# A change to a kernel

A Trainium2 kernel in raw Bass. Each change is traced through the code before it is run; then its result is given, and at the end why.

## The inputs

From the reference program:

~~~python
D_MODEL = 1024
BATCH = 1
SEQ = 256
DEPTH = 2
N_MIXERS = 2
N_CONV_LAYERS = (DEPTH + 1) // 2
N_SSD_LAYERS = DEPTH // 2
RMS_EPS = 1e-6
FFN_RESIDUAL_WEIGHT = 0.5
D_FF = 2816
SC_WIDTH = 3
SSD_EXPAND = 2
D_INNER = SSD_EXPAND * D_MODEL
SSD_HEAD_DIM = 64
SSD_HEADS = D_INNER // SSD_HEAD_DIM
SSD_GROUPS = 8
SSD_HPG = SSD_HEADS // SSD_GROUPS
D_STATE = 128
SSD_CONV_WIDTH = 4
SSD_CONV_DIM = D_INNER + 2 * SSD_GROUPS * D_STATE
SSD_IN_DIM = D_INNER + SSD_CONV_DIM + SSD_HEADS
SSD_CHUNK = 128
N_MEM = 256
XA_HEADS = 4
XA_HEAD_DIM = D_MODEL // XA_HEADS
kernel_name = "hybrid_shortconv_ssd_macaron_memxattn"
~~~

The reference program's inputs, by name, type and shape:

~~~text
x: float32 [1, 256, 1024]
mem: float32 [1, 256, 1024]
ffn_norm: float32 [2, 2, 1024]
ffn_w_gate_up: float32 [2, 2, 1024, 5632]
ffn_w_down: float32 [2, 2, 2816, 1024]
mix_norm: float32 [2, 1024]
conv_w_in: float32 [1, 1024, 3072]
conv_kernel: float32 [1, 3, 1024]
conv_w_out: float32 [1, 1024, 1024]
ssd_w_in: float32 [1, 1024, 6176]
ssd_conv_kernel: float32 [1, 4, 4096]
ssd_conv_bias: float32 [1, 4096]
ssd_dt_bias: float32 [1, 32]
ssd_a_log: float32 [1, 32]
ssd_d_skip: float32 [1, 32]
ssd_gate_norm: float32 [1, 2048]
ssd_w_out: float32 [1, 2048, 1024]
xa_norm: float32 [2, 1024]
xa_mem_norm: float32 [2, 1024]
xa_w_q: float32 [2, 1024, 1024]
xa_w_kv: float32 [2, 1024, 2048]
xa_w_o: float32 [2, 1024, 1024]
final_norm: float32 [1024]
~~~

## The kernel

This version passes the check below. Parts that the changes do not touch are left out, as marked.

~~~python
from contextlib import ExitStack
import numpy as np
import concourse.bass as bass
from concourse import mybir
F32 = mybir.dt.float32
F32R = mybir.dt.float32r
ALU = mybir.AluOpType
ACT = mybir.ActivationFunctionType
AX = mybir.AxisListType
P = 128
SEQ = 256
D_MODEL = 1024
KT = D_MODEL // P
D_FF = 2816
FT = D_FF // P
# ... lines 16 to 18 left out
GROUPS = 8
HPG = 4
HD = 64
SSD_HEADS = GROUPS * HPG
CHUNK = 128
D_INNER = SSD_HEADS * HD
# ... lines 25 to 31 stand in the diff
AHEAD = 3
N_NORMS = 11
C_GAIN = 0
C_EYE = C_GAIN + N_NORMS * KT
C_CONVK = C_EYE + P
C_SSDK = C_CONVK + KT * 3
C_SSDB = C_SSDK + 32 * 4
C_GATE = C_SSDB + 32
C_DTB = C_GATE + IT
# ... lines 41 to 54 stand in the diff
LAST_NORM = 8
def plan():
    first, uses, n, used = {}, {}, 0, [0] * 4
# ... lines 58 to 64 stand in the diff
    return first, uses, n
def trunk(nc, x_t, mem_t, small, w_gu, w_down, w_conv_in, w_conv_out, w_z, w_xbc, w_dt, w_ssd_out,
          w_q, w_k, w_v, w_o, out_t):
    first, uses, n_units = plan()
    width = []
    for _, units, w in PHASES:
        width += [w] * units
    with ExitStack() as ctx:
        def sb(name, shape, dt=F32):
            return ctx.enter_context(nc.sbuf_tensor(name, shape, dt))
        def sb_at(name, shape, dt=F32):
# ... lines 76 to 79 left out
        def sem(name):
            return ctx.enter_context(nc.semaphore(name))
        x = sb("x", [P, KT, SEQ])
        h = sb("h", [P, 2, KT, SEQ], F32R)
        h_hi, h_lo = h[:, 0], h[:, 1]
        a, a_hi_at = sb_at("a", [P, 2, FT, SEQ], F32R)
        a_hi, a_lo, a_lo_at = a[:, 0], a[:, 1], a_hi_at + 4 * FT * SEQ
        raw = sb("raw", [P, SLOTS, DOWN_W])
        w_hi, w_hi_at = zip(*(sb_at(f"w_hi{s}", [P, DOWN_W], F32R) for s in range(SLOTS)))
        w_lo, w_lo_at = zip(*(sb_at(f"w_lo{s}", [P, DOWN_W], F32R) for s in range(SLOTS)))
# ... lines 90 to 96 left out
        decay = nc.alloc_sbuf_tensor_at("decay", [P, GROUPS, 2, HPG * CHUNK], F32, offset=mark + (-mark) % 32)
# ... lines 98 to 100 left out
        def over(name, shape, dt=F32):
            t = nc.alloc_sbuf_tensor_at(name, shape, dt, offset=at[0])
            at[0] += 4 * int(np.prod(shape[1:]))
            return t
# ... lines 105 to 115 stand in the diff
        t1, t2, gate = ([t[:, i] for i in range(2)] for t in (t1_all, t2_all, gate_all))
        padded = sb("padded", [P, 4 + SEQ])
        acc = [sb(f"acc{i}", [P, SEQ]) for i in range(2)]
        corr = [sb(f"corr{i}", [P, SEQ]) for i in range(2)]
# ... lines 120 to 127 left out
        xn = sb("xn", [P, 2, GW])
        xd = sb("xd", [P, 2, GW])
        normed = [t[:, i] for t in (t1_all, t2_all, gate_all, xd) for i in range(2)]
        y_off, xs = t1
        y = [t2_all, sb("y1", [P, 2, GW])]
        sq_y, zs = sq[2], gate_all
        mem_sq, mem_ssq = acc
        var_y, rms_y = sb("var_y", [P, 2]), sb("rms_y", [P, 2])
        rms_n, rms_mem_n, var_n, root_n, sum_y, root_y = (
# ... lines 137 to 149 stand in the diff
        unit_done = sem("unit_done")
        evac = [sem(f"evac{b}") for b in range(4)]
        corr_ready, t_ready = sem("corr_ready"), sem("t_ready")
        silu_ready = sem("silu_ready")
        ahi_ready, a_ready = sem("ahi_ready"), sem("a_ready")
        x_ready = sem("x_ready")
        hhi_ready, h_ready = sem("hhi_ready"), sem("h_ready")
        sq_ready, ssq_step, mem_step = sem("sq_ready"), sem("ssq_step"), sem("mem_step")
        ss_done, rms_n_ready, spread_done, rms_ready = (sem(n) for n in ("ss_done", "rms_n_ready", "spread_done", "rms_ready"))
        consts = sem("consts")
        ones_set, pads_set = sem("ones_set"), sem("pads_set")
        dve_step, act_step, pool_step = sem("dve_step"), sem("act_step"), sem("pool_step")
        mem_hi, mem_lo = sem("mem_hi"), sem("mem_lo")
        kv_hi, k_ready = sem("kv_hi"), sem("k_ready")
# ... lines 164 to 175 stand in the diff
        y_done, yo_done, zs_ready, y_ready, ysq_ready, yn_ready = (
            sem(n) for n in ("y_done", "yo_done", "zs_ready", "y_ready", "ysq_ready", "yn_ready"))
        yt_done, yhi_ready, yt_ready = sem("yt_done"), sem("yhi_ready"), sem("yt_ready")
        out_ready, out_landed = sem("out_ready"), sem("out_landed")
        def at_least(eng, s, value):
            if isinstance(value, int) and value <= 0:
                return
            eng.wait_ge(s, value)
        def gain(b, k):
            return cst[:, C_GAIN + b * KT + k:C_GAIN + b * KT + k + 1]
        def col(c0, i):
            return cst[:, c0 + i:c0 + i + 1]
# ... lines 188 to 190 left out
        CONV_A, Q_A = FT, {0: FT + KT, 1: 3 * FT + 2 * KT}
        X_COUNT = {n: KT * i for i, n in enumerate(("down0", "conv_out", "o0", "down1", "down2", "o1", "down3"))}
        pair_first, pair_count = {}, 0
        for name, units, _ in PHASES:
# ... lines 195 to 200 stand in the diff
        def x_signal(phase, k):
            if phase in X_COUNT:
                return x_ready, X_COUNT[phase] + k + 1
            b, use = bank_use(phase, k)
# ... lines 205 to 214 stand in the diff
        @block.sync
        def _(sp):
            sp.dma_start(cst[:, 0:C_CONVK], small[:, 0:C_CONVK]).then_inc(gain_in, 16)
            def load(n, src, i=0):
                at_least(sp, lo_ready, n - SLOTS + 1 + SLOTS * i)
                sp.dma_start(raw[:, n % SLOTS, 0:width[n]], src).then_inc(landed[n % SLOTS], 16)
            def load_x(c):
                sp.dma_start(x[:, 2 * c:2 * c + 2, :], x_t[:, 2 * c:2 * c + 2, :]).then_inc(x_in[c], 16)
            def load_phase(name, w, units):
# ... lines 224 to 231 left out
                if name == "gu0":
                    sp.dma_start(cst[:, C_CONVK:C_ALL], small[:, C_CONVK:C_ALL]).then_inc(cst_in, 16)
                    sp.dma_start(mem[:, :, :], mem_t).then_inc(mem_in, 16)
# ... lines 235 to 237 left out
                else:
                    with sp.Fori(1, units // SLOTS) as i:
                        for s in range(SLOTS):
                            load(n0 + s, w[bass.ds(i * SLOTS + s, 1)].rearrange("a p n -> p (a n)"), i)
# ... lines 242 to 255 stand in the diff
            sp.wait_ge(out_landed, 16 * KT)
        @block.scalar
        def _(act):
            def copy(out, in_, scale=1.0):
                return nc.scalar.activation(out, in_, ACT.Copy, scale=scale)
            def split(n, i=0):
                if n >= n_units:
                    return
                s = n % SLOTS
                act.wait_ge(landed[s], 16 * (n // SLOTS + 1) + 16 * i)
                at_least(act, unit_done, n - SLOTS + 1 + SLOTS * i)
                copy(w_hi[s][:, 0:width[n]], raw[:, s, 0:width[n]]).then_inc(hi_ready, 1)
# ... lines 268 to 292 left out
            def corr_copy(b, k, n, i=0):
                act.wait_ge(unit_done, n + 1 + 4 * i)
                copy(corr[k % 2][:, :], bank[b][:, SEQ:]).then_inc(corr_ready, 1)
# ... lines 296 to 354 left out
            def attention(layer):
                n0 = first[f"q{layer}"]
                for s in range(24):
# ... lines 358 to 365 left out
                    for h in range(HEADS):
                        if s == 11 + 2 * h:
                            act.wait_ge(max_ready, HEADS * layer + h + 1)
                            for tt in range(2):
                                nc.scalar.activation(probs[h][:, tt, :], bank[5][:, tt * 256:tt * 256 + 256], ACT.Exp,
                                                     bias=neg_mx[:, tt:tt + 1], accum_out=tot[:, tt:tt + 1]).then_inc(exp_ready, 1)
# ... lines 372 to 394 left out
            def new_mem(layer, k):
                copy(mn_hi[:, k, :], mem[:, k, :], gain(NORM_MEM + layer, k)).then_inc(mem_hi, 1)
            def pt_part(layer, h):
                act.wait_ge(pt_done, HEADS * layer + h + 1)
                at_least(act, o_done, HEADS * layer + h)
                copy(pt_hi[:, :, :], bank[6][:, 0:512].rearrange("p (a n) -> p a n", a=2)).then_inc(pthi_ready, 1)
# ... lines 401 to 421 stand in the diff
                        nc.scalar.activation(d["e"][:, :, :], d["abs"][:, :, :], ACT.Exp, scale=-1.0).then_inc(dt_e, 1)
# ... lines 423 to 447 stand in the diff
                    if t < SSD_UNITS:
                        split(nx + t + AHEAD)
                    g = G - 4
                    if 0 <= g < GROUPS and q == 1:
                        act.wait_ge(yt_done, g + 1)
                        for u in range(2):
                            j = 2 * g + u
                            copy(a_hi[:, j, :], bank[5][:, u * SEQ:u * SEQ + SEQ], col(C_GATE, j)).then_inc(yhi_ready, 1)
# ... lines 456 to 463 left out
                    if 0 <= g < GROUPS and q == 2:
                        act.wait_ge(state_done, g + 1)
                        at_least(act, yo_done, g)
                        copy(state, bank[4][:, 0:GW]).then_inc(st_ready, 1)
                    g = G - 1
                    if 0 <= g < GROUPS:
                        if q == 1:
                            act.wait_ge(cb_done, 2 * g + 2)
                            at_least(act, state_done, g - 1)
                            copy(b_nat[g % 2], bank[6][:, 256:384]).then_inc(bn_ready, 1)
                        if q == 2:
# ... lines 475 to 485 stand in the diff
                        if q == 1:
                            at_least(act, y_ready, g)
                            nc.scalar.activation(zs[:, :, :], z[:, :, g * GW:g * GW + GW], ACT.Silu).then_inc(zs_ready, 1)
                    g = G - 3
# ... lines 490 to 521 left out
                    square(0, k)
                split(n)
            for k in range(6, KT):
                square(0, k)
# ... lines 526 to 533 stand in the diff
            ssd()
            attention(1)
            ffn(3)
        @block.vector
        def _(dve):
            chain = [0]
            def step(ins):
                chain[0] += 1
                ins.then_inc(dve_step, 1)
                dve.wait_ge(dve_step, chain[0])
            def tt(out, a, b, op=ALU.mult):
                return nc.vector.tensor_tensor(out, a, b, op)
            def stt(out, a, scalar, b, op0=ALU.mult, op1=ALU.mult):
                return nc.vector.scalar_tensor_tensor(out=out, in0=a, scalar=scalar, in1=b, op0=op0, op1=op1)
            def rest_of(lo, value, hi):
                return tt(lo, value, hi.bitcast(F32), ALU.subtract)
            def split(n, i=0):
                if n >= n_units:
                    return
                s = n % SLOTS
                dve.wait_ge(hi_ready, n + 1 + SLOTS * i)
                rest_of(w_lo[s][:, 0:width[n]], raw[:, s, 0:width[n]], w_hi[s][:, 0:width[n]]).then_inc(lo_ready, 1)
# ... lines 556 to 734 left out
                project_out(f"o{layer}", 1, 4, None)
            def mem_rest(layer, k):
                dve.wait_ge(mem_hi, KT * layer + k + 1)
                stt(mn_lo[:, k, :], mem[:, k, :], gain(NORM_MEM + layer, k), mn_hi[:, k, :].bitcast(F32),
# ... lines 739 to 750 stand in the diff
                step(stt(d["c"][:, :, :], d["u"][:, :, :], -1.0, d["e"][:, :, :], op0=ALU.add, op1=ALU.subtract))
                step(nc.vector.reciprocal(d["inv"][:, :, :], d["u"][:, :, :]))
                step(tt(d["c"][:, :, :], d["c"][:, :, :], d["inv"][:, :, :]))
                dve.wait_ge(dt_ln, 1)
# ... lines 755 to 791 stand in the diff
                    g = G - 4
                    if 0 <= g < GROUPS and q == 1:
                        dve.wait_ge(yhi_ready, 2 * g + 2)
                        for u in range(2):
                            j = 2 * g + u
                            stt(a_lo[:, j, :], bank[5][:, u * SEQ:u * SEQ + SEQ], col(C_GATE, j),
                                a_hi[:, j, :].bitcast(F32), op1=ALU.subtract).then_inc(yt_ready, 1)
# ... lines 799 to 825 left out
                    if 0 <= g < GROUPS and q == 2:
                        dve.wait_ge(xd_ready, g + 1)
                        at_least(dve, yt_done, g - 1)
                        dve.wait_ge(y_done, g + 1)
                        tt(y[g % 2][:, :, :], bank[7][:, :].rearrange("p (a n) -> p a n", a=2), xd[:, :, :], ALU.add).then_inc(y_added, 1)
# ... lines 831 to 846 stand in the diff
                            tt(xs.rearrange("p (r n) -> p r n", r=HPG),
                               xn[:, 0, :].rearrange("p (r n) -> p r n", r=HPG), heads_over(dsd, g)).then_inc(xs_ready, 1)
                for k in range(KT):
                    dve.wait_ge(unit_done, nx + SSD_UNITS + k + 1)
                    b, use = bank_use("ssd_out", k)
                    tt(x[:, k, :], bank[b][:, k // 4 * SEQ:k // 4 * SEQ + SEQ], x[:, k, :], ALU.add).then_inc(evac[b], 1)
# ... lines 853 to 920 left out
                def step(ins, done=pool_step):
                    ins.then_inc(done, 1)
                    if done is pool_step:
                        chain[0] += 1
                        pool.wait_ge(pool_step, chain[0])
# ... lines 926 to 962 left out
        def _(pe):
            def mm(out, lhs, rhs, start, stop, check=False):
                return nc.tensor.matmul(out, lhs, rhs, start=start, stop=stop, skip_group_check=check)
            def three(out, lh, ll, rh, rl, start, stop, check=False):
                mm(out, lh, rh, start, False, check)
                mm(out, lh, rl, False, False, check)
                return mm(out, ll, rh, False, stop, check)
# ... lines 970 to 974 left out
            def unit(n, out, blocks, k0, r, start, stop, i=0, ready=None, check=False, part=None):
                s = n % SLOTS
                pe.wait_ge(lo_ready, n + 1 + SLOTS * i)
                for k in part or range(blocks):
                    if ready:
                        pe.wait_ge(ready[0], ready[1] + k0 + k + 1)
                    w = slice(k * P, k * P + P)
                    ins = three(out[:, 0:SEQ], w_hi[s][:, w], w_lo[s][:, w], r[:, 0, k0 + k, :], r[:, 1, k0 + k, :],
                                start and k == 0, stop and k == blocks - 1, check)
                if k == blocks - 1:
                    ins.then_inc(unit_done, 1)
            def pair_unit(n, out, blocks, k0, r, start, stop, i=0, ready=None, part=None):
                s = n % SLOTS
                pe.wait_ge(lo_ready, n + 1 + SLOTS * i)
                for k in part or range(blocks):
                    if ready:
                        pe.wait_ge(ready[0], ready[1] + k0 + k + 1)
                    w = slice(k * P, k * P + P)
                    ins = pairs(out, w_hi[s][:, w], w_lo[s][:, w], r[:, :, k0 + k, :], start and k == 0, stop and k == blocks - 1)
                if k == blocks - 1:
                    ins.then_inc(unit_done, 1)
# ... lines 996 to 1004 left out
            def norm_sums(b):
                at_least(pe, rms_ready, SS_INDEX[b])
                if b == "mem":
                    pe.wait_ge(mem_step, 2 * KT + 2)
                    terms = [mem_ssq]
                else:
                    pe.wait_ge(ssq_step, ADDS * (b + 1))
                    pe.wait_ge(sq_ready, KT * (b + 1))
                    terms = [ssq, sq[(KT - 1) % 3]]
                for t in range(2):
                    for i, term in enumerate(terms):
                        ins = mm(bank[4][:, 256 + 2 * t:258 + 2 * t], term[:, t * P:t * P + P], ones[:, 0:2], i == 0, i == len(terms) - 1)
                ins.then_inc(ss_done, 1)
            def norm_spread(b):
                pe.wait_ge(rms_n_ready, SS_INDEX[b] + 1)
                source = rms_mem_n if b == "mem" else rms_n
                for t in range(2):
                    ins = nc.tensor.transpose(bank[4][:, t * P:t * P + P], source[:, t:t + 1].broadcast_to((P, P)), cst[:, C_EYE:C_EYE + P])
                ins.then_inc(spread_done, 1)
            def free(phase, t, banks=4, i=0):
                b, use = bank_use(phase, t, banks)
                at_least(pe, evac[b], use + i)
                return bank[b]
# ... lines 1028 to 1077 left out
            def natural_unit(n, outs, k0, l_hi, l_lo, start, stop, ready=None):
                s = n % SLOTS
                pe.wait_ge(lo_ready, n + 1)
                for k in range(4):
                    if ready:
                        pe.wait_ge(ready[0], ready[1] + k0 + k + 1)
                    w = slice(k * 256, k * 256 + 256)
                    for t in range(2):
                        lt = slice(t * P, t * P + P)
                        ins = three(outs[t][:, 0:256], l_hi[:, k0 + k, lt], l_lo[:, k0 + k, lt], w_hi[s][:, w], w_lo[s][:, w],
                                    start and k == 0, stop and k == 3)
                ins.then_inc(unit_done, 1)
            def attention(layer):
# ... lines 1091 to 1093 left out
                for s in range(KT, 24):
                    if s < 2 * KT:
                        t = s - KT
                        unit(n0 + s, free(f"k{layer}", t), KT, 0, mn, True, True,
                             ready=(mem_lo, KT * layer) if t == 0 else None)
                    else:
                        c, u = divmod(s - 2 * KT, 2)
                        if u == 0:
                            outs = [free(f"v{layer}", 2 * c + t) for t in range(2)]
# ... lines 1103 to 1122 left out
            def output_tile(layer, t, k0, k1):
# ... lines 1124 to 1132 left out
                                k == 0, k == KT - 1)
                if k1 == KT:
                    ins.then_inc(unit_done, 1)
            def wait_v(layer, h):
# ... lines 1137 to 1189 stand in the diff
                        unit(nx + t, half(out, k), KT, 0, a, k < 4, False,
                             ready=(yt_ready, 0) if k == 0 else None, check=True)
# ... lines 1192 to 1201 stand in the diff
                        ins.then_inc(cb_done, 1)
                        nc.tensor.transpose(bank[6][:, 256:384], act_xbc[0][:, 0:P], cst[:, C_EYE:C_EYE + P]).then_inc(cb_done, 1)
                    g = G - 4
                    if 0 <= g < GROUPS and q == 0:
                        pe.wait_ge(yn_ready, 2 * g + 2)
                        pe.wait_ge(xn_ready, min(g + 3, GROUPS))
                        pe.wait_ge(xd_ready, min(g + 3, GROUPS))
# ... lines 1209 to 1214 left out
                    if 0 <= g < GROUPS and q == 1:
# ... lines 1216 to 1222 left out
                        for c in range(2):
                            for r in range(HPG):
                                mc = slice(c * 512 + r * P, c * 512 + r * P + P)
                                xc = slice(r * HD, r * HD + HD)
                                ins = mm(bank[7][:, c * GW + r * HD:c * GW + r * HD + HD], m[g % 2][:, mc], xn[:, c, xc], True, True)
                        ins.then_inc(y_done, 1)
                    if 0 <= g < GROUPS and q == 3:
                        pe.wait_ge(st_ready, g + 1)
                        mm(bank[4][:, 256:512], c_t[g % 3][:, P:2 * P], state, True, True).then_inc(yo_done, 1)
# ... lines 1232 to 1239 stand in the diff
                                ins = nc.tensor.transpose(bank[5][:, c * 256 + u * P:c * 256 + u * P + P],
                                                          act_xbc[2 + u][:, c * P:c * P + P], cst[:, C_EYE:C_EYE + P])
                        ins.then_inc(xt_done, 1)
                for k in range(KT):
                    out = bank[k] if k < 4 else free("ssd_out", k)
                    unit(nx + SSD_UNITS + k, half(out, k), KT, KT, a, False, True,
                         ready=(yt_ready, 0) if k == 0 else None, check=True)
# ... lines 1247 to 1251 left out
            for t in range(KT):
                pair_unit(first["conv_out"] + t, free("conv_out", t), KT, 0, a, True, True,
                     ready=(a_ready, CONV_A) if t == 0 else None)
# ... lines 1255 to 1262 left out
def _units(w):
    k, m = w.shape
    return w.reshape(k // P, P, m // P, P).transpose(2, 1, 0, 3).reshape(m // P, P, k)
def _halves(w, parts):
    u = _units(w)
    m, _, k = u.shape
    return u.reshape(m, P, parts, k // parts).transpose(0, 2, 1, 3).reshape(m * parts, P, k // parts)
# ... lines 1270 to 1275 stand in the diff
    return np.broadcast_to(v.reshape(1, -1), (P, v.size))
def kernel(**inputs):
    import concourse.bacc as bacc
    from concourse.bass_utils import run_bass_kernel_spmd
# ... lines 1280 to 1282 left out
    ssd_in = t["ssd_w_in"][0]
    xbc = ssd_in[:, D_INNER:D_INNER + 4096].reshape(D_MODEL, 32, P)
    order = [i for g in range(GROUPS) for i in (16 + g, 24 + g, 2 * g, 2 * g + 1)]
    ones = np.ones((P, P), np.float32)
    upper = np.triu(ones)
    gains = [t["ffn_norm"][0, 0], t["mix_norm"][0], t["xa_norm"][0], t["ffn_norm"][0, 1], t["ffn_norm"][1, 0],
             t["mix_norm"][1], t["xa_norm"][1], t["ffn_norm"][1, 1], t["final_norm"], t["xa_mem_norm"][0], t["xa_mem_norm"][1]]
    small = np.concatenate([
        *[_tiles(g) for g in gains], np.eye(P, dtype=np.float32),
        t["conv_kernel"][0].reshape(3, KT, P).transpose(2, 1, 0).reshape(P, KT * 3),
        t["ssd_conv_kernel"][0].reshape(4, 32, P)[:, order].transpose(2, 1, 0).reshape(P, 128),
# ... lines 1294 to 1300 stand in the diff
        "small": small,
        "w_gu": np.stack([_units(w) for w in gu]),
# ... lines 1303 to 1311 stand in the diff
        "w_v": np.stack([_natural(w[:, D_MODEL:]) for w in t["xa_w_kv"]]),
        "w_o": np.stack([_units(w) for w in t["xa_w_o"]]),
    }
    arrays = {k: np.ascontiguousarray(v) for k, v in arrays.items()}
# ... lines 1316 to 1321 left out
~~~

## The check

Each version is built for the chip and then run in the instruction-level simulator with its race detector on. The run must end, and the outputs must be finite and agree with the reference within bounds. A version can fail by a data race, a semaphore race, a deadlock, NaN or inf, wrong values, a read of memory that it has not written, or a refusal by the build. The simulator fills memory that was never written with NaN and refuses most reads of bytes that still belong to an earlier tile.

## Change 1, to the kernel above

~~~diff
--- before.py
+++ after.py
@@ -25,7 +25,6 @@
 IT = D_INNER // P
 GW = D_INNER // GROUPS
 EPS = 1e-6
-MASKED = -1e30
 UNIT_W = KT * P
 DOWN_W = FT // 2 * P
 SLOTS = 4
@@ -41,14 +40,14 @@
 C_ALOG = C_DTB + SSD_HEADS
 C_DSKIP = C_ALOG + SSD_HEADS
 C_TRI = C_DSKIP + SSD_HEADS
-C_MASK = C_TRI + P
-C_ALL = C_MASK + P
+C_PICK = C_TRI + P
+C_ALL = C_PICK + SSD_HEADS
 NORM_MIX0, NORM_XA0, NORM_MIX1, NORM_XA1, NORM_FINAL, NORM_MEM = 1, 2, 5, 6, 8, 9
 PHASES = [
     ("gu0", 44, UNIT_W), ("down0", 16, DOWN_W), ("conv_in", 24, UNIT_W), ("conv_out", 8, UNIT_W),
     ("q0", 8, UNIT_W), ("k0", 8, UNIT_W), ("v0", 8, UNIT_W), ("o0", 8, UNIT_W),
     ("gu1", 44, UNIT_W), ("down1", 16, DOWN_W), ("gu2", 44, UNIT_W), ("down2", 16, DOWN_W),
-    ("z", 16, UNIT_W), ("xbc", 32, UNIT_W), ("ssd_out", 16, UNIT_W),
+    ("dt", 1, UNIT_W), ("z", 16, UNIT_W), ("xbc", 32, UNIT_W), ("ssd_out", 16, UNIT_W),
     ("q1", 8, UNIT_W), ("k1", 8, UNIT_W), ("v1", 8, UNIT_W), ("o1", 8, UNIT_W),
     ("gu3", 44, UNIT_W), ("down3", 16, DOWN_W),
 ]
@@ -58,7 +57,7 @@
     for name, units, _ in PHASES:
         first[name], uses[name] = n, list(used)
         n += units
-        tiles = units // 2 if name[:4] == "down" or name == "ssd_out" else units
+        tiles = units // 2 if name[:4] == "down" or name in ("z", "ssd_out") else units if units > 1 else 0
         banks = 2 if name[:4] == "down" else 4
         for b in range(banks):
             used[b] += tiles // banks
@@ -105,11 +104,12 @@
         probs_all = nc.alloc_sbuf_tensor_at("probs", [P, HEADS, 2, N_MEM], F32, offset=at[0])
         probs = [probs_all[:, h] for h in range(HEADS)]
         m = over("m", [P, 2 * HPG * CHUNK])
-        wdt = over("wdt", [P, KT, SSD_HEADS])
+        rows = over("rows", [P, SEQ], F32R)
+        cb = over("cb", [P, SEQ])
         assert at[0] <= nc.sbuf_base
         cst = sb("cst", [P, C_ALL])
         ones = sb("ones", [P, P])
-        eye_r, mask_r = (sb(n, [P, P], F32R) for n in ("eye_r", "mask_r"))
+        pick = sb("pick", [P, SSD_HEADS], F32R)
         ssq, sq = sb("ssq", [P, SEQ]), [sb(f"sq{i}", [P, SEQ]) for i in range(3)]
         rms, rms_k, rms_mem = sb("rms", [P, SEQ]), sb("rms_k", [P, SEQ]), sb("rms_mem", [P, SEQ])
         t1_all, t2_all, gate_all = (sb(n, [P, 2, SEQ]) for n in ("t1", "t2", "gate"))
@@ -137,13 +137,14 @@
             sb(n, [P, 2]) for n in ("rms_n", "rms_mem_n", "var_n", "root_n", "sum_y", "root_y"))
         H = SSD_HEADS
         d = {n: sb("dt_" + n, [P, 2, H]) for n in ("sp", "nacum")}
-        for i, n in enumerate(("x", "abs", "e", "u", "ln", "c", "inv", "da")):
+        for i, n in enumerate(("x", "abs", "e", "u", "ln", "c", "inv")):
             c0 = UNIT_W + SEQ + i % 2 * 2 * H
             d[n] = raw[:, i // 2, c0:c0 + 2 * H].rearrange("p (c h) -> p c h", c=2)
         a_exp, e_acum, dsd, rest = (sb(n, [P, H]) for n in ("a_exp", "e_acum", "dsd", "rest"))
+        da = corr[1][:, :].rearrange("p (c h) -> p c h", c=2)
         tri = cst[:, C_TRI:C_TRI + P]
         bank = [ctx.enter_context(nc.psum_tensor(f"bank{i}", [P, 512], F32)) for i in range(8)]
-        mem_in, gain_in, cst_in, dt_in = sem("mem_in"), sem("gain_in"), sem("cst_in"), sem("dt_in")
+        mem_in, gain_in, cst_in = sem("mem_in"), sem("gain_in"), sem("cst_in")
         x_in = [sem(f"x_in{c}") for c in range(KT // 2)]
         landed = [sem(f"landed{s}") for s in range(SLOTS)]
         hi_ready, lo_ready = sem("hi_ready"), sem("lo_ready")
@@ -164,12 +165,14 @@
         s_done, max_ready, exp_ready, probs_ready = sem("s_done"), sem("max_ready"), sem("exp_ready"), sem("probs_ready")
         pt_done, pthi_ready, pt_ready = sem("pt_done"), sem("pthi_ready"), sem("pt_ready")
         o_done, ohi_ready, o_ready = sem("o_done"), sem("ohi_ready"), sem("o_ready")
-        dt_done, dt_x, dt_e, dt_u, dt_ln, dt_a = (sem(n) for n in ("dt_done", "dt_x", "dt_e", "dt_u", "dt_ln", "dt_a"))
+        dt_sum, dt_done, dt_x, dt_e, dt_u, dt_ln = (sem(n) for n in ("dt_sum", "dt_done", "dt_x", "dt_e", "dt_u", "dt_ln"))
         da_ready = sem("da_ready")
         acum_done, acum_ready, acum_exp, dsd_ready = sem("acum_done"), sem("acum_ready"), sem("acum_exp"), sem("dsd_ready")
-        l_done, decay_ready = sem("l_done"), sem("decay_ready")
-        normed_ready, conv_begun, xbc_ready, y_added = (sem(n) for n in ("normed_ready", "conv_begun", "xbc_ready", "y_added"))
-        cb_done, bn_ready, m_ready = sem("cb_done"), sem("bn_ready"), sem("m_ready")
+        row_hi, row_rest, row_lo, rows_ready = (sem(n) for n in ("row_hi", "row_rest", "row_lo", "rows_ready"))
+        l_done, diff_ready, decay_ready = sem("l_done"), sem("diff_ready"), sem("decay_ready")
+        normed_ready, nhi_ready, nh_ready = sem("normed_ready"), sem("nhi_ready"), sem("nh_ready")
+        conv_begun, xbc_ready, y_added = (sem(n) for n in ("conv_begun", "xbc_ready", "y_added"))
+        cb_done, cb_ready, bn_ready, m_ready = sem("cb_done"), sem("cb_ready"), sem("bn_ready"), sem("m_ready")
         xt_done, xn_ready, xd_ready, xs_ready = sem("xt_done"), sem("xn_ready"), sem("xd_ready"), sem("xs_ready")
         state_done, st_ready = sem("state_done"), sem("st_ready")
         yoff_ready, ysum_ready, rmsy_ready = sem("yoff_ready"), sem("ysum_ready"), sem("rmsy_ready")
@@ -195,6 +198,9 @@
             if name in X_COUNT or name[:2] == "gu":
                 pair_first[name] = pair_count
                 pair_count += KT if name in X_COUNT else units
+            if name == "down2":
+                pair_first["dt"] = pair_count
+                pair_count += 1
         OUT_NORM = {"down0": 1, "conv_out": 2, "o0": 3, "down1": 4, "down2": 5, "ssd_out": 6, "o1": 7, "down3": 8}
         SS_INDEX = {0: 0, "mem": 1, 1: 2, 2: 3, 3: 4, 4: 5, 5: 6, 6: 7, 7: 8, 8: 9}
         ADDS = KT - 2
@@ -205,10 +211,11 @@
             return evac[b], use + 1
         def a_out(k):
             return mem[:, k, :]
-        H_FIRST = [KT * (b + (b > NORM_MIX1)) for b in range(LAST_NORM)]
-        H_EXTRA = KT * (NORM_MIX1 + 1)
+        H_FIRST = [KT * b for b in range(LAST_NORM)]
+        H_NORMED = 8
+        PAIRS = GROUPS * HPG // 2
         def decays_by(s):
-            return 0 if s < 4 else min(14, (s - 3) * 14 // 12)
+            return 0 if s < 5 else min(PAIRS, s - 4 if s < 12 else 2 * s - 15)
         SSD_STEPS = 4 * (GROUPS + 3) + 2
         SSD_UNITS = 4 * GROUPS + KT
         block = ctx.enter_context(nc.Block())
@@ -242,14 +249,14 @@
             sources = {"gu": w_gu, "down": w_down, "q": w_q, "k": w_k, "v": w_v, "o": w_o}
             whole = {"conv_in": w_conv_in, "conv_out": w_conv_out, "z": w_z, "xbc": w_xbc, "ssd_out": w_ssd_out}
             for name, units, _ in PHASES:
-                if name in whole:
+                if name == "dt":
+                    load(first["dt"], w_dt[0])
+                elif name in whole:
                     load_phase(name, whole[name], units)
                 else:
                     load_phase(name, sources[name[:-1]][int(name[-1])], units)
                 if name == "ssd_out":
                     sp.dma_start(mem[:, :, :], mem_t).then_inc(mem_in, 16)
-                if name == "down1":
-                    sp.dma_start(wdt[:, :, :], w_dt).then_inc(dt_in, 16)
             for k in range(KT):
                 sp.wait_ge(out_ready, k + 1)
                 sp.dma_start(out_t[:, k, :], a_out(k)).then_inc(out_landed, 16)
@@ -401,21 +408,26 @@
             def o_part(layer, h):
                 act.wait_ge(o_done, HEADS * layer + h + 1)
                 copy(a_hi[:, 2 * h:2 * h + 2, :], bank[7][:, 0:512].rearrange("p (a n) -> p a n", a=2)).then_inc(ohi_ready, 1)
-            def decays(l):
-                g, c = l // 2, l % 2
-                act.wait_ge(l_done, l + 1)
-                for r in range(HPG):
-                    hd = g * HPG + r
-                    ins = nc.scalar.activation(decay[:, g, c, r * P:r * P + P], bank[5 + l % 2][:, r * P:r * P + P],
-                                               ACT.Exp, bias=d["nacum"][:, c, hd:hd + 1])
-                ins.then_inc(decay_ready, 1)
+            def decays(j):
+                g, r = j // 2, j % 2 * 2
+                act.wait_ge(diff_ready, j + 1)
+                pair = decay[:, g, :, r * P:r * P + 2 * P]
+                nc.scalar.activation(pair, pair, ACT.Exp).then_inc(decay_ready, 1)
+            def evict_z(c):
+                act.wait_ge(unit_done, first["z"] + 4 * c + 4)
+                for tt in range(2):
+                    b = 2 * (c % 2) + tt
+                    copy(z[:, tt, c * 512:c * 512 + 512], bank[b][:, :], rms_n[:, tt:tt + 1]).then_inc(evac[b], 1)
+            def normed_hi(k):
+                act.wait_ge(normed_ready, k + 1)
+                copy(a_hi[:, H_NORMED + k, :], normed[k]).then_inc(nhi_ready, 1)
             def ssd():
                 nz = first["z"]
+                split(first["dt"] + AHEAD)
+                corr_copy(7, 0, first["dt"])
                 lcount = 0
                 for s in range(16):
                     split(nz + s + AHEAD)
-                    if s == 1:
-                        act.wait_ge(rms_n_ready, SS_INDEX[NORM_MIX1] + 1)
                     if s == 2:
                         norm(NORM_MIX1)
                         act.wait_ge(dt_x, 1)
@@ -423,25 +435,24 @@
                         nc.scalar.activation(a_exp[:, :], cst[:, C_ALOG:C_ALOG + H], ACT.Exp).then_inc(dt_e, 1)
                         act.wait_ge(dt_u, 1)
                         nc.scalar.activation(d["ln"][:, :, :], d["u"][:, :, :], ACT.Ln).then_inc(dt_ln, 1)
-                    if s % 2:
-                        act.wait_ge(unit_done, nz + s + 1)
-                        g = s // 2
-                        for tt in range(2):
-                            b = 2 * (g % 2) + tt
-                            copy(z[:, tt, g * GW:g * GW + GW], bank[b][:, 0:GW], rms_n[:, tt:tt + 1]).then_inc(evac[b], 1)
-                    if s == 3:
+                    if s % 4 == 0 and s:
+                        evict_z(s // 4 - 1)
+                    if s == 4:
+                        act.wait_ge(acum_done, 1)
+                        copy(rows[:, :], bank[7][:, 0:SEQ]).then_inc(row_hi, 1)
                         act.wait_ge(acum_ready, 2)
                         nc.scalar.activation(e_acum[:, :], d["nacum"][:, 1, :], ACT.Exp, scale=-1.0).then_inc(acum_exp, 1)
                         nc.scalar.activation(dsd[:, :], rest[:, :], ACT.Exp).then_inc(acum_exp, 1)
-                    while lcount < decays_by(s):
+                        act.wait_ge(row_rest, 1)
+                        copy(rows[0:2 * H, :], acc[0][0:2 * H, :]).then_inc(row_lo, 1)
+                    if 5 <= s < 5 + KT:
+                        normed_hi(s - 5)
+                    while lcount < decays_by(s - 1):
                         decays(lcount)
                         lcount += 1
-                act.wait_ge(unit_done, nz + 16)
-                for k in range(KT):
-                    act.wait_ge(normed_ready, k + 1)
-                    copy(h_hi[:, k, :], normed[k]).then_inc(hhi_ready, 1)
-                for l in range(lcount, 16):
-                    decays(l)
+                evict_z(3)
+                for j in range(lcount, PAIRS):
+                    decays(j)
                 nx = first["xbc"]
                 for t in range(SSD_STEPS):
                     G, q = divmod(t, 4)
@@ -475,11 +486,16 @@
                             act.wait_ge(xt_done, g + 1)
                             at_least(act, y_done, g)
                             at_least(act, xs_ready, g)
-                            copy(xn[:, :, :], bank[5][:, :].rearrange("p (a n) -> p a n", a=2)).then_inc(xn_ready, 1)
+                            x_nat = bank[5][:, :].rearrange("p (a n) -> p a n", a=2)
+                            for r in range(HPG):
+                                hd, xc = g * HPG + r, slice(r * HD, r * HD + HD)
+                                for c in range(2):
+                                    ins = copy(xn[:, c, xc], x_nat[:, c, xc], d["sp"][:, c, hd:hd + 1])
+                            ins.then_inc(xn_ready, 1)
                             at_least(act, y_added, g)
                             for r in range(HPG):
-                                ins = copy(xd[:, :, r * HD:r * HD + HD], bank[5][:, :].rearrange("p (a n) -> p a n", a=2)[:, :, r * HD:r * HD + HD],
-                                           col(C_DSKIP, g * HPG + r))
+                                xc = slice(r * HD, r * HD + HD)
+                                ins = copy(xd[:, :, xc], x_nat[:, :, xc], col(C_DSKIP, g * HPG + r))
                             ins.then_inc(xd_ready, 1)
                     g = G - 2
                     if 0 <= g < GROUPS:
@@ -526,8 +542,7 @@
             ffn(0)
             conv()
             act.wait_ge(cst_in, 16)
-            copy(eye_r[:, :], cst[:, C_EYE:C_EYE + P]).then_inc(consts, 1)
-            copy(mask_r[:, :], cst[:, C_MASK:C_MASK + P]).then_inc(consts, 1)
+            copy(pick[:, :], cst[:, C_PICK:C_PICK + SSD_HEADS]).then_inc(consts, 1)
             attention(0)
             ffn(1)
             ffn(2)
@@ -739,12 +754,16 @@
                     op1=ALU.subtract).then_inc(mem_lo, 1)
             def heads_over(t, g):
                 return t[:, g * HPG:g * HPG + HPG].unsqueeze(2).broadcast_to((P, HPG, HD))
-            def dt_chain():
+            def normed_lo(k):
+                dve.wait_ge(nhi_ready, k + 1)
+                rest_of(a_lo[:, H_NORMED + k, :], normed[k], a_hi[:, H_NORMED + k, :]).then_inc(nh_ready, 1)
+            def dt_x_part():
                 dve.wait_ge(dt_done, 1)
                 for c in range(2):
-                    step(stt(d["x"][:, c, :], bank[7][:, c * H:c * H + H], rms_n[:, c:c + 1],
+                    step(stt(d["x"][:, c, :], bank[7][:, c * P:c * P + H], rms_n[:, c:c + 1],
                              cst[:, C_DTB:C_DTB + H], op1=ALU.add))
                 stt(d["abs"][:, :, :], d["x"][:, :, :], -1.0, d["x"][:, :, :], op1=ALU.max).then_inc(dt_x, 1)
+            def dt_chain():
                 dve.wait_ge(dt_e, 2)
                 nc.vector.tensor_scalar(d["u"][:, :, :], d["e"][:, :, :], 1.0, None, ALU.add).then_inc(dt_u, 1)
                 dve.wait_ge(dt_u, 1)
@@ -755,37 +774,59 @@
                 step(tt(d["c"][:, :, :], d["ln"][:, :, :], d["c"][:, :, :], ALU.subtract))
                 step(stt(d["sp"][:, :, :], d["x"][:, :, :], 0.0, d["c"][:, :, :], op0=ALU.max, op1=ALU.add))
                 for c in range(2):
-                    ins = stt(d["da"][:, c, :], d["sp"][:, c, :], -1.0, a_exp[:, :])
+                    ins = stt(da[:, c, :].rearrange("p (a n) -> p a n", n=H), d["sp"][:, c, :].unsqueeze(1).broadcast_to((P, P // H, H)), -1.0,
+                              a_exp[:, :].unsqueeze(1).broadcast_to((P, P // H, H)))
                 ins.then_inc(da_ready, 1)
             def acum_chain():
                 dve.wait_ge(acum_done, 1)
-                nc.vector.tensor_scalar(d["nacum"][:, :, :], bank[7][:, 64:64 + 2 * H].rearrange("p (c h) -> p c h", c=2),
+                nc.vector.tensor_scalar(d["nacum"][:, :, :], bank[7][:, 256:256 + 2 * H].rearrange("p (c h) -> p c h", c=2),
                                         -1.0, None, ALU.mult).then_inc(acum_ready, 1)
                 dve.wait_ge(acum_ready, 1)
-                tt(rest[:, :], bank[7][:, 128:128 + H], d["nacum"][:, 0, :], ALU.add).then_inc(acum_ready, 1)
+                tt(rest[:, :], bank[7][:, 256 + 2 * H:256 + 3 * H], d["nacum"][:, 0, :], ALU.add).then_inc(acum_ready, 1)
+                dve.wait_ge(row_hi, 1)
+                rest_of(acc[0][:, :], bank[7][:, 0:SEQ], rows[:, :]).then_inc(row_rest, 1)
+            def diffs(j):
+                g, r0 = j // 2, j % 2 * 2
+                dve.wait_ge(l_done, j + 1)
+                for r in range(2):
+                    hd = g * HPG + r0 + r
+                    for c in range(2):
+                        ins = nc.vector.tensor_scalar(decay[:, g, c, (r0 + r) * P:(r0 + r) * P + P],
+                                                      bank[5 + j % 2][:, (2 * r + c) * P:(2 * r + c) * P + P],
+                                                      d["nacum"][:, c, hd:hd + 1], 0.0, ALU.add, ALU.min)
+                ins.then_inc(diff_ready, 1)
             def ssd():
                 nz = first["z"]
+                split(first["dt"] + AHEAD)
+                dve.wait_ge(corr_ready, pair_first["dt"] + 1)
+                tt(acc[1][:, :], bank[7][:, 0:SEQ], corr[0][:, :], ALU.add).then_inc(dt_sum, 1)
+                lcount = 0
                 for s in range(16):
-                    split(nz + s + AHEAD)
                     if s == 1:
                         norm(NORM_MIX1)
                         dve.wait_ge(rms_n_ready, SS_INDEX[NORM_MIX1] + 1)
                     if s == 2:
+                        dt_x_part()
+                    split(nz + s + AHEAD)
+                    if s == 2:
                         dt_chain()
-                    if s == 3:
-                        acum_chain()
                         dve.wait_ge(rms_ready, SS_INDEX[NORM_MIX1] + 1)
                     if s == 4:
+                        acum_chain()
+                    if s == 5:
+                        dve.wait_ge(row_lo, 1)
+                        rest_of(rows[H:2 * H, :], acc[0][H:2 * H, :], rows[H:2 * H, :]).then_inc(rows_ready, 1)
                         dve.wait_ge(acum_exp, 2)
-                        tt(dsd[:, :], dsd[:, :], d["sp"][:, 0, :]).then_inc(dsd_ready, 1)
-                        dve.wait_ge(dsd_ready, 1)
-                    if s >= 4 and s < 12:
+                    if 4 <= s < 4 + KT:
                         k = s - 4
                         stt(normed[k], x[:, k, :], gain(NORM_MIX1, k), rms[:, :]).then_inc(normed_ready, 1)
-                dve.wait_ge(unit_done, nz + 16)
-                for k in range(KT):
-                    dve.wait_ge(hhi_ready, H_EXTRA + k + 1)
-                    rest_of(h_lo[:, k, :], normed[k], h_hi[:, k, :]).then_inc(h_ready, 1)
+                    if 5 < s <= 5 + KT:
+                        normed_lo(s - 6)
+                    while lcount < decays_by(s - 1):
+                        diffs(lcount)
+                        lcount += 1
+                for j in range(lcount, PAIRS):
+                    diffs(j)
                 nx = first["xbc"]
                 for t in range(SSD_STEPS):
                     G, q = divmod(t, 4)
@@ -831,16 +872,18 @@
                     g = G - 1
                     if 0 <= g < GROUPS:
                         if q == 1:
-                            dve.wait_ge(bn_ready, g + 1)
+                            dve.wait_ge(cb_done, 2 * g + 2)
+                            at_least(dve, m_ready, 2 * g)
+                            tt(cb[:, :].rearrange("p (c n) -> p c n", c=2), bank[6][:, 0:SEQ].rearrange("p (c n) -> p c n", c=2),
+                               tri.unsqueeze(1).broadcast_to((P, 2, P))).then_inc(cb_ready, 1)
+                            dve.wait_ge(cb_ready, g + 1)
                         if q in (1, 2):
                             c = q - 1
                             dve.wait_ge(decay_ready, 2 * g + 2)
                             at_least(dve, y_done, g - 1)
-                            for r in range(HPG):
-                                hd = g * HPG + r
-                                ins = stt(m[g % 2][:, c * 512 + r * P:c * 512 + r * P + P], decay[:, g, c, r * P:r * P + P],
-                                          d["sp"][:, c, hd:hd + 1], bank[6][:, c * P:c * P + P])
-                            ins.then_inc(m_ready, 1)
+                            tt(m[g % 2][:, c * 512:c * 512 + 512].rearrange("p (r n) -> p r n", r=HPG),
+                               decay[:, g, c, :].rearrange("p (r n) -> p r n", r=HPG),
+                               cb[:, c * P:c * P + P].unsqueeze(1).broadcast_to((P, HPG, P))).then_inc(m_ready, 1)
                         if q == 2:
                             dve.wait_ge(xn_ready, g + 1)
                             at_least(dve, state_done, g)
@@ -1137,53 +1180,69 @@
                 for mt in range(2):
                     vb, use = bank_use(f"v{layer}", 2 * h + mt)
                     pe.wait_ge(evac[vb], use + 1)
-            def decays(l):
-                g, c = l // 2, l % 2
-                if l == 0:
-                    pe.wait_ge(cst_in, 16)
-                    pe.wait_ge(consts, 2)
-                at_least(pe, decay_ready, l - 1)
-                out = bank[5 + l % 2]
-                mm(out[:, :].rearrange("p (r n) -> p r n", r=HPG), eye_r[:, :], mask_r[:, :].unsqueeze(1).broadcast_to((P, HPG, CHUNK)), True, False, True)
-                for r in range(HPG):
-                    hd = g * HPG + r
-                    ins = mm(out[:, r * P:r * P + P], d["da"][:, c, hd:hd + 1].broadcast_to((P, P)), tri, False, r == HPG - 1, True)
+            def decays(j):
+                g, r0 = j // 2, j % 2 * 2
+                if j == 0:
+                    pe.wait_ge(consts, 1)
+                    pe.wait_ge(rows_ready, 1)
+                at_least(pe, diff_ready, j - 1)
+                for r in range(2):
+                    hd = g * HPG + r0 + r
+                    ins = mm(bank[5 + j % 2][:, r * SEQ:r * SEQ + SEQ], pick[:, hd:hd + 1].broadcast_to((P, P)), rows[:, :], True, True)
                 ins.then_inc(l_done, 1)
+            def wide_unit(n, outs, k0, l_hi, l_lo, start, stop, ready=None, part=range(2)):
+                s = n % SLOTS
+                pe.wait_ge(lo_ready, n + 1)
+                for k in part:
+                    if ready:
+                        pe.wait_ge(ready[0], ready[1] + k0 + k + 1)
+                    w = slice(k * 512, k * 512 + 512)
+                    for t in range(2):
+                        lt = slice(t * P, t * P + P)
+                        ins = three(outs[t][:, :], l_hi[:, k0 + k, lt], l_lo[:, k0 + k, lt], w_hi[s][:, w], w_lo[s][:, w],
+                                    start and k == 0, stop and k == 1)
+                if k == 1:
+                    ins.then_inc(unit_done, 1)
             def ssd():
-                nz = first["z"]
+                nd, nz = first["dt"], first["z"]
                 lcount = 0
+                h_now = (h_ready, H_FIRST[NORM_MIX1])
+                pair_unit(nd, bank[7], KT, 0, h, True, True, ready=h_now, part=range(KT - 1))
                 for s in range(16):
-                    c, u = divmod(s, 2)
+                    c, u = divmod(s, 4)
                     if u == 0:
                         outs = [free("z", 2 * c + t) for t in range(2)]
-                    natural_unit(nz + s, outs, 4 * u, h_hi, h_lo, u == 0, u == 1, (h_ready, H_FIRST[NORM_MIX1]) if s < 2 else None)
+                    if s == 0:
+                        wide_unit(nz, outs, 0, h_hi, h_lo, True, False, part=range(1))
+                        pair_unit(nd, bank[7], KT, 0, h, True, True, ready=h_now, part=range(KT - 1, KT))
+                        wide_unit(nz, outs, 0, h_hi, h_lo, True, False, part=range(1, 2))
+                        norm_sums(NORM_MIX1)
+                    else:
+                        wide_unit(nz + s, outs, 2 * u, h_hi, h_lo, u == 0, u == 3)
                     if s == 1:
-                        norm_sums(NORM_MIX1)
-                        pe.wait_ge(dt_in, 16)
+                        norm_spread(NORM_MIX1)
+                        pe.wait_ge(dt_sum, 1)
                         for t in range(2):
-                            lt = slice(t * P, t * P + P)
-                            for k in range(KT):
-                                for part in (h_hi, h_lo):
-                                    ins = mm(bank[7][:, t * H:t * H + H], part[:, k, lt].bitcast(F32), wdt[:, k, :],
-                                             k == 0 and part is h_hi, k == KT - 1 and part is h_lo)
+                            ins = nc.tensor.transpose(bank[7][:, t * P:t * P + P], acc[1][:, t * P:t * P + P], cst[:, C_EYE:C_EYE + P])
                         ins.then_inc(dt_done, 1)
-                    if s == 2:
-                        norm_spread(NORM_MIX1)
                     if s == 3:
                         pe.wait_ge(da_ready, 1)
                         for cc in range(2):
-                            mm(bank[7][:, 64 + cc * H:64 + cc * H + H], tri, d["da"][:, cc, :], True, True)
-                        mm(bank[7][:, 128:128 + H], ones[:, :], d["da"][:, 0, :], True, True).then_inc(acum_done, 1)
+                            mm(bank[7][:, 256 + cc * H:256 + cc * H + H], tri, da[:, cc, 0:H], True, True)
+                            mm(bank[7][:, cc * P:cc * P + P], da[:, cc, :], tri, True, True)
+                        mm(bank[7][:, 256 + 2 * H:256 + 3 * H], ones[:, :], da[:, 0, 0:H], True, True).then_inc(acum_done, 1)
                     while lcount < decays_by(s):
                         decays(lcount)
                         lcount += 1
-                for l in range(lcount, 16):
-                    decays(l)
                 nx = first["xbc"]
                 for t in range(SSD_STEPS):
                     G, q = divmod(t, 4)
                     if G < GROUPS:
-                        unit(nx + t, free("xbc", t), KT, 0, h, True, True, ready=(h_ready, H_EXTRA) if t == 0 else None)
+                        unit(nx + t, free("xbc", t), KT, H_NORMED, a, True, True,
+                             ready=(nh_ready, -H_NORMED) if t == 0 else None)
+                        if t == 0:
+                            for j in range(lcount, PAIRS):
+                                decays(j)
                     elif t < SSD_UNITS:
                         k = t - 4 * GROUPS
                         out = free("ssd_out", k) if k < 4 else bank[k % 4]
@@ -1192,10 +1251,10 @@
                     g = G - 1
                     if 0 <= g < GROUPS and q == 0:
                         pe.wait_ge(xbc_ready, 4 * g + 2)
-                        at_least(pe, m_ready, 2 * g)
+                        at_least(pe, cb_ready, g)
                         at_least(pe, bn_ready, g)
                         if g == 0:
-                            pe.wait_ge(decay_ready, 16)
+                            pe.wait_ge(diff_ready, PAIRS)
                         for c in range(2):
                             lc = slice(c * P, c * P + P)
                             ins = mm(bank[6][:, c * P:c * P + P], act_xbc[0][:, lc], c_t[g % 3][:, lc], True, True)
@@ -1232,8 +1291,6 @@
                     g = G - 1
                     if 0 <= g < GROUPS and q == 1:
                         pe.wait_ge(xbc_ready, 4 * g + 4)
-                        if g == 0:
-                            pe.wait_ge(decay_ready, 16)
                         at_least(pe, yt_ready, 2 * (g - 2))
                         for c in range(2):
                             for u in range(2):
@@ -1270,6 +1327,9 @@
 def _natural(w):
     k, m = w.shape
     return w.reshape(2, 4, P, m // 256, 256).transpose(3, 0, 2, 1, 4).reshape(m // 128, P, 1024)
+def _wide(w):
+    k, m = w.shape
+    return w.reshape(4, 2, P, m // 512, 512).transpose(3, 0, 2, 1, 4).reshape(m // 128, P, 1024)
 def _tiles(v):
     return v.reshape(-1, P).T
 def _rows(v):
@@ -1294,7 +1354,8 @@
         t["ssd_conv_bias"][0].reshape(32, P)[order].T,
         _tiles(t["ssd_gate_norm"][0]),
         _rows(t["ssd_dt_bias"][0]), _rows(t["ssd_a_log"][0]), _rows(t["ssd_d_skip"][0]),
-        upper, np.tril(np.full((P, P), MASKED, np.float32), -1)], axis=1)
+        upper, np.concatenate([np.tile(np.eye(SSD_HEADS, dtype=np.float32), (3, 1)), np.zeros((P - 3 * SSD_HEADS, SSD_HEADS), np.float32)])],
+        axis=1)
     arrays = {
         "x_t": t["x"][0].T.reshape(KT, P, SEQ).transpose(1, 0, 2),
         "mem_t": t["mem"][0].T.reshape(KT, P, N_MEM).transpose(1, 0, 2),
@@ -1303,9 +1364,9 @@
         "w_down": np.stack([_halves(w, 2) for w in t["ffn_w_down"].reshape(4, D_FF, D_MODEL)]),
         "w_conv_in": _units(conv_in),
         "w_conv_out": _units(t["conv_w_out"][0]),
-        "w_z": _natural(ssd_in[:, :D_INNER]),
+        "w_z": _wide(ssd_in[:, :D_INNER]),
         "w_xbc": _units(xbc[:, order].reshape(D_MODEL, 4096)),
-        "w_dt": ssd_in[:, D_INNER + 4096:].reshape(KT, P, SSD_HEADS).transpose(1, 0, 2),
+        "w_dt": _units(np.tile(ssd_in[:, D_INNER + 4096:], (1, P // SSD_HEADS))),
         "w_ssd_out": _halves(t["ssd_w_out"][0], 2)[[*range(0, 16, 2), *range(1, 16, 2)]],
         "w_q": np.stack([_units(w) for w in t["xa_w_q"]]),
         "w_k": np.stack([_units(w[:, :D_MODEL]) for w in t["xa_w_kv"]]),
~~~

### Trace

1. The diff, hunk by hunk.
 - Constants: `MASKED` and `C_MASK` go; `C_PICK` (32 columns) arrives; `PHASES` gains a one-unit `"dt"` phase before `"z"`.
 - `plan()`: z counts 8 bank tiles, dt counts 0.
 - SBUF: `wdt` becomes `rows` (F32R) and `cb`; `eye_r`, `mask_r` become `pick`; `da` moves from `raw` to `corr[1]`.
 - Semaphores: new `dt_sum`, `row_*`, `rows_ready`, `diff_ready`, `nhi_ready`, `nh_ready`, `cb_ready`; `dt_in`, `dt_a` go. `pair_first["dt"]` is added.
 - `H_FIRST` loses its extra term; `H_NORMED = 8`; decays become 16 pairs.
 - SP: w_dt is an ordinary weight load.
 - ACT: exp in place on `decay`, `evict_z`, `normed_hi`, row splitting, `xn` scaled by sp.
 - DVE: `normed_lo`, `diffs`, masked `cb`, one wide `m` product.
 - PE: `wide_unit`, split `pair_unit`, transposes of dt, row cumsums, pick matmuls, xbc from `a`.
 - Host: `_wide`, tiled `w_dt`, pick columns.

2. Widths. `small` ends with upper (128) and a pick block of 96+32 rows by 32 columns, which matches `C_ALL = C_PICK + SSD_HEADS`. `_units(np.tile(...,(1,4)))` gives [1,128,1024], loaded as `w_dt[0]` with width UNIT_W. `_wide` gives (chunk, 4, P, 2, 512), so unit 4c+u holds K tiles 2u and 2u+1 of chunk c. `wide_unit(nz + s, outs, 2 * u, ...)` reads exactly those, with out 512 fp32 wide, one bank.

3. Slots. One extra unit shifts n by one from z onwards. Slot, `landed` and `lo_ready` values all come from n, as `n % SLOTS` and `16 * (n // SLOTS + 1)`, so alignment of a phase to 4 is not needed.

4. Bank counts. z: c=0 uses banks 0,1; c=1 2,3; c=2 0,1; c=3 2,3. `evict_z` increments `evac[2*(c%2)+tt]`, two per bank, and `tiles = 16 // 2` adds 8//4 = 2. The conditional parses as units if units > 1 else 0, so dt adds none. Agreement.

5. The dt unit. `part=range(KT - 1)` ends with k=6, no increment; the second call ends with k=7 and increments. Between them z's k=0 part writes other banks, so bank 7's accumulation bits are untouched. The z unit increments only at k=1, after dt. Is `corr[0]` free when ACT copies? Its last DVE read belongs to down2; the dt unit waits for all eight `h_ready`, which follow x from down2. Closed by `ready=h_now`. `pair_first["dt"]` is the count after down2, and one is added for later phases.

6. dt values. `acc[1]` holds [4×32 copies of heads, tokens]; its transpose gives [token, head], read at `c * P:c * P + H`. PE waits `dt_sum` before overwriting bank 7, and writes cumsums only after `da_ready`, behind the x reads. `da` in `corr[1]` is [P,2,128], four copies of 32; out shape [P,4,32] matches both broadcasts. `tri` reached PE through ACT's `cst_in` wait, `dt_e` and `da_ready`.

7. Rows. `mm(bank[7][:, cc*P...], da[:, cc, :], tri)` gives acum by [head copy, token]. ACT rounds all rows to F32R; DVE leaves the remainder in `acc[0]`; ACT writes rows 0..63 with the rounded remainder; DVE replaces 32..63 by the second remainder. Rows 64..95 keep the high part, and rows 96..127 meet zeros in `pick`. The sum over three copies is acum. Both inputs of `rest_of(rows[H:2H], ...)` start at partition 32, one quadrant. The matmul operands `pick` and `rows` are both F32R, and both are produced as F32R.

8. Bank 7 after `acum_done`: ACT's `copy(rows[:, :], bank[7][:, 0:SEQ])` and DVE's nacum read at 256.. are unordered. Likewise bank 6: ACT's `b_nat` copy and DVE's cb product both wait only `cb_done >= 2g+2`, where DVE formerly waited `bn_ready`. These are two reads. The Trainium skill's PSUM page says reads by two engines of one bank and quadrant collide on silicon. No bytes are written by either side, so no data is raced; whether the simulator's detector counts read against read is not settled by any printed line. A risk stays open.

9. Deadlock at the first trips. DVE: split(nd+3), `corr_ready`, split(nz+3), norm at s=1, then `dt_x_part`. PE's `norm_sums` comes at s=0 and spread at s=1, after `rms_n_ready`. The old ACT obtained `rms_n_ready` before its own norm call, so that signal does not need ACT's norm. ACT at s=2 waits the spread, then `dt_x`, `dt_u`. DVE's split(nz+5) after `dt_x` needs ACT's split at s=2, already issued before the norm, with unit_done nz+2 from PE s=1. PE s=3 needs lo nz+4, given at DVE s=0.
 At s=4: ACT row_hi, waits acum_ready 2, then row_rest; DVE gives acum_ready before waiting row_hi, and row_rest after. No cycle.
 At s=5, PE decays(0) waits `rows_ready`, which needs row_lo and split(nz+8), itself needing unit_done nz+5 from s=4. Runs.

10. Middle and last trips. PE decays(j) at s; diffs and exp use `decays_by(s - 1)`. s=7: PE j=2 waits diff_ready 1, given at DVE s=6. s=14: j=12 waits 11; DVE s=14 reaches decays_by(13)=11. s=15 leaves 15 issued; j=14 waits 13, DVE s=15 reaches 13. The last, j=15, is issued after xbc unit 0, which needs evac from `evict_z(2)` (ACT s=12), lo nx+1 (DVE s=13) and nh_ready 8 (DVE s=13). All precede the remaining diffs. No cycle.

11. Difference layout. PE writes r*256 + c*128; DVE reads `(2 * r + c) * P`, same. `min` with 0 keeps exp at most 1, and `tri` on `cb` zeroes i > j. ACT's pair [P,2,256] covers exactly the four blocks written before `diff_ready`. PE's reuse of bank 5+j%2 waits diff_ready j-1, i.e. pair j-2 read. Bank 6 for cb waits `diff_ready, PAIRS`; bank 5 for xt comes later on PE.

12. `a` tiles 8..15 hold normed inputs. Wait value: -8+8+k+1 = k+1. Overwrite by gated y begins at g=4, G=8, t=33, after `yt_done` 5 from t=32, and PE completes matmuls in program order, so xbc unit 31 is finished. ssd_out's first half reads tiles 0..7 only. The first write at s=5 follows down2's units through unit_done. Whether hidden overlays sit in tiles 8..15 is in left-out lines.

13. Scaling. sp moves from `m` to `xn`; `xs` = xn*dsd, where dsd lost its sp product; chunk 0 is covered once. `xd` still takes raw x. cb(g) is guarded by `cb_ready` for DVE and PE; `m_ready` still rises by 2 per group.

14. Overlay space: rows+cb take 2048 bytes against wdt's 1024; with m, 6144 bytes from the same base as the 8192-byte probs. Removed `eye_r`, `mask_r` and 96 cst columns more than pay elsewhere. `xd` holds normed[6..7]; ACT's overwrite waits `xt_done`, behind `nh_ready` 8.

15. Weighing. No certain fault appears. The riskiest new access is the overwrite of `a` tiles 8..15, closed by `act.wait_ge(yt_done, g + 1)`. The remaining doubts are the unordered reads of banks 6 and 7 and overlays in unseen lines. Forecast: the version passes.

Verdict before the run: it passes the check (chance of passing: 77 in 100).

### Result

The version failed with a data race.

~~~text
PsumBankConflict: PSUM bank conflict (core 0): DVE READ(bank7) and the earlier Activation READ(bank7) both use PSUM bank 7, partitions 0-31, and nothing orders them: the earlier instruction is Activation instruction #728 and engine DVE is only synchronized with Activation instructions through #725.
Prior Instruction I-2090 : ACT Activation wait:S[acum_done]>=1 out=[dt.float32r@rows_53_set:[[256, 128], [1, 256]]] in=[dt.float32@bank7_set:[[512, 128], [1, 256]], 0, 1, 0] func=ActivationFunctionType.Copy  update:S[row_hi]++1
Current Instruction I-4654 : DVE TensorScalarPtr wait:S[acum_done]>=1 out=[dt.float32@dt_nacum_set:[[64, 128], [1, 64]]] in=[dt.float32@bank7_set+256:[[512, 128], [1, 64]], -1] op0=AluOpType.mult reverse0=False op1=AluOpType.bypass reverse1=False apply_transpose=False is_tensor_scalar_addr=False is_scalar_tensor_tensor=False is_tensor_tensor_scan=False negate_second_output=False  update:S[acum_ready]++1
~~~

## Trying a fix

Step 8 already found this fault. DVE's `nacum` read, I-4654, and Activation #728, the `rows` copy I-2090, both wait only `acum_done>=1` on bank 7; DVE knows Activation through #725. Waits on `row_hi` and, for step 8's bank 6 twin, on `bn_ready` supply the order.

~~~diff
--- before.py
+++ after.py
@@ -780,4 +780,5 @@
             def acum_chain():
                 dve.wait_ge(acum_done, 1)
+                dve.wait_ge(row_hi, 1)
                 nc.vector.tensor_scalar(d["nacum"][:, :, :], bank[7][:, 256:256 + 2 * H].rearrange("p (c h) -> p c h", c=2),
                                         -1.0, None, ALU.mult).then_inc(acum_ready, 1)
@@ -874,4 +875,5 @@
                         if q == 1:
                             dve.wait_ge(cb_done, 2 * g + 2)
+                            dve.wait_ge(bn_ready, g + 1)
                             at_least(dve, m_ready, 2 * g)
                             tt(cb[:, :].rearrange("p (c n) -> p c n", c=2), bank[6][:, 0:SEQ].rearrange("p (c n) -> p c n", c=2),
~~~

Each DVE read now follows the completed Activation read of its bank. ACT signals `row_hi` before it waits for `acum_ready`, so no cycle forms; the `bn_ready` wait stood at the same step before the change. No count or space total moves. The remaining risk is a second fault, hidden until now, in the overlays or in left-out lines such as those that use `a`, `acc` and `corr`. That risk is moderate, and a pass is more likely. Chance of passing: 80 in 100.

The patched version passed the check.

The run confirms that with both waits the check passes; neither hunk was run alone, so the bank 6 wait is not proven to be needed, and the patched version was not run on a chip. The patch cures the fault, giving up only the overlap of ACT's and DVE's reads of each bank. The older `cb_done` and `acum_done` waits, and the second `row_hi` wait, are now redundant but harmless.

## Why change 1 failed

The rule goes by bank and partitions, even for reads of disjoint columns; the Trainium skill's PSUM page states it. Before the change DVE's `bn_ready` wait ordered bank 6, and ACT did not touch bank 7 beside `acum_chain`. A chip could be harmed: that page gives ScalarE-read with VectorE-read as a `PSUM_COLLISION`, mostly with wrong data, when the accesses overlap. Whether they overlap here was not run.

The trace in hindsight. Step 8 found the exact pair and cited the collision rule, then left it open: "No bytes are written by either side, so no data is raced". It left undecided whether the detector counts two reads. The check's list does not name PSUM bank conflicts, but the PSUM page includes reads against reads, and the run reported this pair as a data race. The removed `bn_ready` wait pointed to the same rule. Step 15 then wrote "No certain fault appears", ranking the `a` overwrite as riskiest although its wait closes it.

The bank 6 suspicion in step 8 follows the same rule, and the patched version orders that pair through `bn_ready`; no run shows it failing. The decay counts in step 10 (11 for `decays_by(13)`, 15 at s=15) and the byte sums in step 14 recount correctly.

To carry over. When a change gives ScalarE or VectorE a new PSUM access, or swaps a wait on another reader for a wait on the producer, check that the ScalarE and VectorE accesses to that bank and quadrant are ordered with each other, even if both only read and their columns are disjoint.
